# A change to a kernel

A Trainium2 kernel in Tile. Each change is traced through the code before it is run; then its result is given, and at the end why.

## The inputs

From the reference program:

~~~python
D_MODEL = 1024
BATCH = 1
SEQ = 2048
DEPTH = 1
HEAD_DIM = 64
N_MIXERS = 4
GROUP_WIDTH = D_MODEL // N_MIXERS
GROUP_HEADS = GROUP_WIDTH // HEAD_DIM
CHUNK = 128
POOL_WINDOWS = (2, 4, 8, 16)
POOL_GROUPS = len(POOL_WINDOWS)
POOL_GROUP_DIM = GROUP_WIDTH // POOL_GROUPS
WINDOW = 128
SWA_Q_HEADS = GROUP_HEADS
SWA_KV_HEADS = 2
SWA_GROUP = SWA_Q_HEADS // SWA_KV_HEADS
SB_HEADS = GROUP_HEADS
SB_BLOCK = 128
N_BUCKETS = 32
MAX_DISTANCE = 128
D_FF = ((8 * D_MODEL // 3 + 255) // 256) * 256
EPS = 1e-6
IN_SIZES = (GROUP_WIDTH, GROUP_WIDTH, GROUP_WIDTH,
            GROUP_WIDTH, SWA_KV_HEADS * HEAD_DIM, SWA_KV_HEADS * HEAD_DIM,
            GROUP_WIDTH, GROUP_WIDTH, GROUP_WIDTH)
D_IN = sum(IN_SIZES)
kernel_name = "hybrid_parallel_headgroup_trunk"
_first_inputs = setup_inputs
_narrow_inputs = setup_inputs
~~~

The reference program's inputs, by name, type and shape:

~~~text
x: float32 [1, 2048, 1024]
w_in: float32 [1, 1024, 2048]
w_out: float32 [1, 1024, 1024]
sgu_w: float32 [1, 4, 128, 128]
sgu_b: float32 [1, 4, 128]
pool_w: float32 [1, 4, 64, 64]
pool_scale: float32 [1, 256]
swa_sinks: float32 [1, 4]
rel_bias: float32 [32, 4]
mix_out_gain: float32 [1, 1024]
norm_mix: float32 [1, 1024]
norm_ffn: float32 [1, 1024]
w_gate_up: float32 [1, 1024, 5632]
w_down: float32 [1, 2816, 1024]
norm_final: float32 [1024]
~~~

## The kernel

This version passes the check below. Parts that the changes do not touch are left out, as marked.

~~~python
import math
from contextlib import ExitStack
import numpy as np
import concourse.bass as bass
import concourse.tile as tile
from concourse import mybir
F32 = mybir.dt.float32
F32R = mybir.dt.float32r
AF = mybir.ActivationFunctionType
ALU = mybir.AluOpType
PSUM = bass.MemoryType.PSUM
P = 128
T = 2048
D = 1024
KT = D // P
DFF = 2816
NF = DFF // P
HD = 64
CH = 512
NCH = T // CH
NB = T // P
SUB = 256
NS = T // SUB
# ... lines 24 to 49 left out
        rows = slice((g % 2) * HD, (g % 2) * HD + HD)
# ... lines 51 to 55 left out
def _layout(inputs):
# ... lines 57 to 79 left out
    a["pool_scale"] = f["pool_scale"]
    a["swa_sinks"] = f["swa_sinks"]
    a["rel_bias"] = f["rel_bias"]
    for n, v in _constants().items():
        a["c_" + n] = v
    return {n: np.ascontiguousarray(v) for n, v in a.items()}
# ... lines 86 to 92 stand in the diff
def _build(nc, tc, A, top):
    V, S, G = nc.vector, nc.scalar, nc.gpsimd
    def load(out, in_):
        nc.sync.dma_start(out, in_)
    const = top.enter_context(tc.tile_pool(name="const", bufs=1))
    dram = top.enter_context(tc.tile_pool(name="dram", bufs=1, space=bass.MemoryType.DRAM))
# ... lines 99 to 105 stand in the diff
    gmix = const.tile([P, KT], F32, name="gmix")
    load(gmix, A["norm_mix"])
    mhalf = const.tile([P, 16], F32, name="mhalf")
    G.memset(mhalf, -0.5)
    ident = const.tile([P, P], F32, name="ident")
    ones = const.tile([P, P], F32, name="ones")
    def rstd(out, ss, n, pool):
        k = ss.shape[-1]
        t = pool.tile([P, k], F32, name="rs_t", tag=f"rs{k}", bufs=2)
        V.tensor_scalar(t, ss, 1.0 / n, EPS, op0=ALU.mult, op1=ALU.add)
        G.tensor_tensor(out, t, mhalf[:, :k], op=ALU.pow)
    def normed(pool, x, g, out):
        ss = pool.tile([P, 1], F32, name="fss", tag="fss", bufs=2)
        S.activation(out, x, AF.Square, accum_out=ss)
        r = pool.tile([P, 1], F32, name="fr", tag="fr", bufs=2)
        rstd(r, ss, D, pool)
        V.scalar_tensor_tensor(out, x, r, g, op0=ALU.mult, op1=ALU.mult)
    psum = top.enter_context(tc.tile_pool(name="psum", bufs=2, space=PSUM))
    rx = const.tile([P, NB], F32, name="rx")
    with ExitStack() as ph1:
        c1 = ph1.enter_context(tc.tile_pool(name="c1", bufs=1, side="left"))
        sb = ph1.enter_context(tc.tile_pool(name="sb", bufs=2, side="left"))
# ... lines 128 to 135 left out
        def raw_tile(shape, name):
            if spare and name == "wraw":
                tag, n = spare.pop(0)
                return sb.tile(shape, F32, name=name, tag=tag, bufs=n)
            return pp.tile(shape, F32, name=name, tag="raw", bufs=3)
        def stats(s):
            ss = pp.tile([P, 2], F32, name="ss")
# ... lines 143 to 150 left out
            for i in range(2):
                dg = pp.tile([P, P], F32, name="dg", tag="k1")
                V.tensor_scalar(dg, ident, rx[:, 2 * s + i:2 * s + i + 1], None, op0=ALU.mult)
                nc.tensor.matmul(bc[:, i * P:(i + 1) * P], ones, dg, start=True, stop=True)
            rbc = pp.tile([P, SUB], F32, name="rbc", tag="rbc", bufs=2)
            S.copy(rbc, bc[:, :SUB])
            load(rbcd[s], rbc)
            return rbc
        def stored_stats(s):
# ... lines 160 to 177 stand in the diff
            for k in range(0, kt, per):
                raw = raw_tile([P, per, n], "wraw")
                load(raw, src[:, k:k + per])
                g = gmix[:, k0 + k:k0 + k + per].rearrange("p (k o) -> p k o", o=1).broadcast_to([P, per, n])
                V.tensor_tensor(raw, raw, g, op=ALU.mult)
                S.copy(w[:, 0, k:k + per], raw)
                eng.tensor_tensor(w[:, 1, k:k + per], raw, w[:, 0, k:k + per].bitcast(F32), op=ALU.subtract)
            return w
        banks = ["mm", "mm", "z", "z", "tr", "tr"]
        def bank_of():
            return psum.tile([P, CH], F32, name="ps", tag=banks.pop(0) if banks else "mm")
        def proj_cm(h, w):
# ... lines 190 to 196 stand in the diff
            return o
        def proj_tm(h, w, n, i):
            ps = bank_of()
# ... lines 200 to 206 stand in the diff
            return o
        def scaled(ps, rbc):
            t = pp.tile([P, SUB], F32, name="sc", tag="k1")
            V.tensor_tensor(t, ps, rbc, op=ALU.mult)
# ... lines 211 to 225 left out
        def put_v(b, src, scale=1.0):
            src = src.rearrange("p (h d) -> p h d", h=2)
# ... lines 228 to 230 left out
        def stick(c, pair, q):
            ysb = sb.tile([P, 4, 2, HD], F32, name="ysb", tag="ysb", bufs=1)
            acc = [None, None]
            carry = [[1.0] * 4 for _ in range(2)]
            def weights(h, j, i, out):
                n = P * (i + 1) if j == c else CH
                c0 = CH - n
                z = psum.tile([P, CH], F32, name="z", tag="z")
                qs = slice(i * P, (i + 1) * P)
                ks = kstack[h][:, (pair * NCH + j) % KS, :n]
                nc.tensor.matmul(z[:, :n], q[h][:, 0, qs], ks, start=True, stop=False)
                nc.tensor.matmul(z[:, :n], q[h][:, 1, qs], ks, start=False, stop=True)
# ... lines 243 to 250 stand in the diff
                        G.affine_select(out=tl[:, CH - P:CH], in_=tl[:, CH - P:CH], pattern=[[-1, P]],
                                        compare_op=ALU.is_gt, fill=fill, base=0, channel_multiplier=1)
                pr = sb.tile([P, CH + 1], F32, name="pr", tag="pr", bufs=2)
                V.tensor_tensor_scan(pr[:, c0:][:, ::-1], t[:, c0:][:, ::-1], t[:, c0:][:, ::-1],
                                     carry[h][i], op0=ALU.mult, op1=ALU.bypass)
                if j > 0:
                    carry[h][i] = sb.tile([P, 1], F32, name="cr", tag="cr", bufs=12)
                    S.copy(carry[h][i], pr[:, c0:c0 + 1])
                (G if (4 * pair + c, i) in ON_G else V).tensor_tensor(w[:, c0:], w[:, c0:], pr[:, c0 + 1:], op=ALU.mult)
                out.append(w)
            def turn(h, j, kb, wq):
                lo = kb if j == c else 0
                r = slice(lo * P, CH)
                tr = psum.tile([P, CH], F32, name="tr", tag="tr")
# ... lines 265 to 271 left out
            def values(h, j, kb, r, wt):
                vs = vstack[:, 4 * j + kb, h, :]
                first = j == c and kb == 0
                if first:
                    acc[h] = psum.tile([P, CH], F32, name="acc", tag="acc", bufs=1)
                nc.tensor.matmul(acc[h][:, r], vs, wt[:, 0, r], start=first, stop=False)
                nc.tensor.matmul(acc[h][:, r], vs, wt[:, 1, r], start=False, stop=j == 0 and kb == 3)
# ... lines 279 to 285 stand in the diff
                    nc.tensor.matmul(yp[:, i * HD:(i + 1) * HD], accs[:, i * P:(i + 1) * P], stack,
                                     start=True, stop=True)
                S.copy(ysb[:, :, h, :], yp[:, :4 * HD].rearrange("p (i d) -> p i d", d=HD))
            groups = [(h, j) for h in range(2) for j in range(c, -1, -1)]
            prev, late = None, None
            for g in groups + [None]:
                wq = []
                for i in range(4):
# ... lines 294 to 296 left out
                    if prev:
                        now = turn(*prev[0], i, prev[1])
# ... lines 299 to 311 left out
        def make_bias():
            work = raw_tile([P, D], "bwork")
            oh, rb, lh, om = work[:32, :384], work[:32, 896:900], work[:32, 768:896], work[:, 384:768]
            load(rb, A["rel_bias"])
            load(oh, A["c_onehot"])
            load(om, A["c_outside"].broadcast_to([P, 384]))
            for h in range(4):
                V.tensor_copy(lh, rb[:, h:h + 1].broadcast_to([32, P]))
                bp = psum.tile([P, CH], F32, name="bp", tag="ms", bufs=1)
                nc.tensor.matmul(bp[:, :384], lh, oh, start=True, stop=True)
                bs = raw_tile([P, 384], "bs")
                V.tensor_tensor(bs, bp[:, :384], om, op=ALU.add)
                load(biasd[h], bs)
        def mixer_c():
            sinks = fa.tile([P, 4], F32, name="sinks", bufs=1)
            load(sinks, A["swa_sinks"].broadcast_to([P, 4]))
            block = fa.tile([P, 24 * 256], F32, name="block", tag="wv", bufs=1)
# ... lines 329 to 331 left out
            et = block[:, 20 * 256:22 * 256].rearrange("p (h k) -> p h k", h=2)
            cv = block[:, 22 * 256:22 * 256 + 3 * P].rearrange("p (b d) -> p b d", b=3)
            ck = fa.tile([P, 2, P + SUB], F32R, name="ck", tag="v", bufs=1)
            for h in range(4):
# ... lines 336 to 343 stand in the diff
                return rows.rearrange("(o d) t -> o d t", o=1).broadcast_to([2, n, w])
            def swa(s):
                if s > 0:
                    V.tensor_copy(ck[:, :, 0:P], ck[:, :, SUB:].bitcast(F32))
                kr = fa.tile([P, 2, SUB], F32, name="kr", tag="ga")
                for g in range(2):
                    load(kr[:, g], both_halves(cd[s][0, g * HD:(g + 1) * HD, :]))
                S.copy(ck[:, :, P:], kr)
# ... lines 352 to 388 left out
                for i in range(2):
                    for hd in range(4):
                        S.activation(lg[:, i, hd, :], lg[:, i, hd, :], AF.Exp, bias=nm[:, i, hd:hd + 1],
                                     accum_out=su[:, i, hd:hd + 1])
                V.tensor_tensor(su, su, es, op=ALU.add)
                V.reciprocal(su, su)
                for i in range(2):
                    b = 2 * s + i
                    blocks = [1] if b == 0 else [0, 1]
                    r = slice(blocks[0] * P, 256)
                    o = bank("o")
                    for g in range(2):
                        tr = bank("trc")
                        trv = tr.rearrange("p (h k) -> p h k", h=2)
                        for hd in range(2):
                            for u in blocks:
                                nc.tensor.transpose(trv[:, hd, u * P:(u + 1) * P],
                                                    lg[:, i, 2 * g + hd, u * P:(u + 1) * P], ident)
                        S.copy(et[:, :, r], trv[:, :, r])
                        yield 0.45
                        for hd in range(2):
                            for u in blocks:
                                nc.tensor.matmul(o[:, (2 * g + hd) * HD:(2 * g + hd + 1) * HD],
                                                 et[:, hd, u * P:(u + 1) * P], cv[:, i + u, g * HD:(g + 1) * HD],
                                                 start=u == blocks[0], stop=u == 1)
                        yield 0.45
                    ob = o[:, :256].rearrange("p (h d) -> p h d", h=4)
                    sb_ = su[:, i, :].rearrange("p (h o) -> p h o", o=1).broadcast_to([P, 4, HD])
                    V.tensor_tensor(lg[:, i, 0].rearrange("p (h d) -> p h d", h=4), ob, sb_, op=ALU.mult)
                store_y(s, 512, 768, lg[:, :, 0])
            return swa
        def mixer_a():
            sgw = pp.tile([P, 4, P], F32, name="sgw", tag="cw", bufs=1)
            load(sgw, A["sgu_wT"])
            G.affine_select(out=sgw, in_=sgw, pattern=[[0, 4], [1, P]], compare_op=ALU.is_ge, fill=0.0, base=0,
                            channel_multiplier=-1)
            sgb = pp.tile([P, 4], F32, name="sgb", bufs=1)
            load(sgb, A["sgu_bT"])
            def gelu(ps, r):
                xs = fa.tile([P, 512], F32, name="xs", tag="ga")
# ... lines 429 to 436 left out
            def sgu(s, h, w):
                u = pp.tile([P, 2, 256], F32, name="u", tag="u", bufs=1)
                v = fa.tile([P, 2, 256], F32, name="v", tag="v", bufs=1)
                for i in range(2):
                    ps = proj_tm(h, w, 512, i)
                    yield 5.2
                    g = gelu(ps, rx[:, 2 * s + i:2 * s + i + 1])
                    V.tensor_copy(u[:, i, :], g[:, 0:256])
                    gv = g[:, 256:].rearrange("p (h d) -> p h d", h=4)
                    mu = pp.tile([P, 4], F32, name="mu", tag="mu")
                    V.tensor_reduce(mu, gv, axis=mybir.AxisListType.X, op=ALU.add)
                    V.tensor_scalar(mu, mu, -1.0 / HD, None, op0=ALU.mult)
                    mb = mu.rearrange("p (h o) -> p h o", o=1).broadcast_to([P, 4, HD])
                    V.tensor_tensor(gv, gv, mb, op=ALU.add)
                    sq = pp.tile([P, 256], F32, name="sq", tag="k1")
                    G.tensor_tensor(sq, g[:, 256:], g[:, 256:], op=ALU.mult)
                    vs = pp.tile([P, 4], F32, name="vs", tag="vs")
                    V.tensor_reduce(vs, sq.rearrange("p (h d) -> p h d", h=4), axis=mybir.AxisListType.X, op=ALU.add)
                    rv = pp.tile([P, 4], F32, name="rv", tag="rv")
                    rstd(rv, vs, HD, pp)
                    rb = rv.rearrange("p (h o) -> p h o", o=1).broadcast_to([P, 4, HD])
                    V.tensor_tensor(v[:, i, :].rearrange("p (h d) -> p h d", h=4), gv, rb, op=ALU.mult)
                yield 0.0
                for hd in range(4):
                    r = slice(hd * HD, (hd + 1) * HD)
                    m = psum.tile([P, CH], F32, name="m", tag="ms", bufs=1)
                    mv = m[:, :P].rearrange("p (i d) -> p i d", i=2)
                    nc.tensor.matmul(mv, sgw[:, hd, :], v[:, :, r], start=True, stop=True)
                    V.scalar_tensor_tensor(u[:, :, r], mv, sgb[:, hd:hd + 1], u[:, :, r], op0=ALU.add, op1=ALU.mult)
# ... lines 466 to 478 stand in the diff
            load(phead, A["c_head"])
            hist = [pp.tile([P, 16], F32, name=f"hist{t}", bufs=1) for t in range(2)]
            for t in range(2):
                V.memset(hist[t], 0.0)
            def pool(s, h, ws, rbc):
                yb = pp.tile([P, 2, 256], F32, name="yb", tag="u", bufs=1)
                W = SUB + 16
                for t in range(2):
                    ps = proj_cm(h, ws[t])
# ... lines 488 to 502 left out
                    for half, sm in ((0, sums[-2]), (1, sums[-1])):
                        r = slice(half * HD, half * HD + HD)
                        V.scalar_tensor_tensor(pl[r], sm[r, 16:], pinv[r, t:t + 1], xs[r, 16:],
                                               op0=ALU.mult, op1=ALU.subtract)
                        if s == 0:
                            V.tensor_tensor(pl[r, :16], sm[r, 16:32], phead[r, t, :], op=ALU.mult)
                            V.tensor_tensor(pl[r, :16], pl[r, :16], xs[r, 16:32], op=ALU.subtract)
                    o = psum.tile([P, CH], F32, name="po", tag="ms", bufs=1)
# ... lines 511 to 522 stand in the diff
                raw = ring.tile([P, D], F32, name="oraw", tag="raw", bufs=2)
                load(raw, A["w_out"][k * P:(k + 1) * P, :])
                w = ring.tile([P, 2, D], F32R, name="wo", tag="w")
                S.activation(w[:, 0], raw, AF.Copy, scale=gout[:, k:k + 1])
                V.scalar_tensor_tensor(w[:, 1], raw, gout[:, k:k + 1], w[:, 0].bitcast(F32),
# ... lines 528 to 588 stand in the diff
            due = 0.0
            for cost in main:
                due += cost * ratio
                while due > 0:
                    got = next(fill, None)
                    if got is None:
                        due = -1e9
                    else:
                        due -= got
        def tokens(s):
# ... lines 599 to 613 stand in the diff
                    if cost == 0.0:
                        break
                yield from late
                done[0] = s
                late = now
            yield from late
            done[0] = NS
        def keys_queries(n, s, h, rbc, w_k, w_q):
            half = slice((s % 2) * SUB, (s % 2 + 1) * SUB)
            stack_k(scaled(proj_cm(h, w_k), rbc), [k[:, n % KS, half] for k in kstack])
            yield 2.6
            dup_q(scaled(proj_cm(h, w_q), rbc), q[n], half)
            yield 2.6
# ... lines 627 to 653 stand in the diff
                    rbcs[s + 1] = stats(s + 1)
                if s == NS - 1:
                    w_k1 = split_w(A["w_cm"][4], "w_k")
                    w_q1 = split_w(A["w_cm"][5], "w_q")
                vt = fa.tile([P, 2, 256], F32, name="vt", tag="vt", bufs=1)
                for i in range(2):
                    ps = proj_tm(h, lambda k, u: w_v[:, u, k], 384, i)
                    r = rx[:, 2 * s + i:2 * s + i + 1]
                    put_v(2 * s + i, ps[:, 0:P], r)
                    S.activation(vt[:, i, :], ps[:, P:], AF.Copy, scale=r)
                    yield 3.9
# ... lines 665 to 723 stand in the diff
                    V.tensor_tensor(st[:, max(g - 1, 0)], proj_cm(h, w_c[g]), rbc, op=ALU.mult)
# ... lines 725 to 738 stand in the diff
        def upto(limit):
            while reached[0] < limit:
                got = next(source, None)
                if got is None:
                    return
                if isinstance(got, tuple):
# ... lines 745 to 751 stand in the diff
                pass
# ... lines 753 to 789 stand in the diff
            w = ring.tile([P, 2, D], F32R, name="fw", tag="w")
            S.copy(w[:, 0], raw)
            G.tensor_tensor(w[:, 1], raw, w[:, 0].bitcast(F32), op=ALU.subtract)
            return w
        def row_rstd(x):
            ss = fp.tile([P, 2], F32, name="fss", tag="fss")
            junk = fp.tile([P, CH], F32, name="junk", tag="sg")
# ... lines 797 to 799 left out
            r = fp.tile([P, 1], F32, name="fr", tag="fr")
            rstd(r, ss[:, 0:1], D, fp)
            return r
        def next_x(i):
            b = NT + i
            rows = x2d[b // 4][(b % 4) * P:(b % 4 + 1) * P, :]
            x = fp.tile([P, D], F32, name="h2", tag="h2")
# ... lines 807 to 817 stand in the diff
            for f in range(NF):
                ws = [fsplit(A["w_gu"][f, :, u].rearrange("p k m -> p (k m)")) for u in range(2)]
                pss = [[psum.tile([P, CH], F32, name="gu", tag=("mm", "z")[u]) for _ in range(2)] for u in range(2)]
                def gate_up(u, ns):
                    for k in range(KT):
                        sl = slice(k * P, (k + 1) * P)
# ... lines 824 to 850 left out
                if len(acts) == 2 or f == NF - 1:
                    for i in range(NT):
                        t = slice((i % 4) * P, (i % 4 + 1) * P)
                        for n in range(2):
                            cs = slice(n * CH, (n + 1) * CH)
                            ps = psum.tile([P, CH], F32, name="dn", tag="tr")
                            m = [(a[i // 4][:, ai, t], w[:, wi, cs]) for a, w in acts
                                 for ai, wi in ((0, 0), (0, 1), (1, 0))]
                            for j, (l, r) in enumerate(m):
# ... lines 860 to 866 stand in the diff
                load(gfin, A["norm_final"].broadcast_to([P, D]))
            for i in range(NT):
                r = row_rstd(xa[i])
                V.scalar_tensor_tensor(xa[i], xa[i], r, gfin, op0=ALU.mult, op1=ALU.mult)
                load(A["out"][blk * TB + i * P:blk * TB + (i + 1) * P, :], xa[i])
def kernel(**inputs):
# ... lines 873 to 876 left out
    A = {n: nc.dram_tensor("in_" + n, v.shape, mybir.dt.from_np(v.dtype), kind="ExternalInput").ap()
         for n, v in arrays.items()}
    A["out"] = nc.dram_tensor("out_0", (T, D), F32, kind="ExternalOutput").ap()
# ... lines 880 to 883 left out
~~~

## The check

Each version is built for the chip and then run in the instruction-level simulator with its race detector on. The run must end, and the outputs must be finite and agree with the reference within bounds. A version can fail by a data race, a semaphore race, a deadlock, NaN or inf, wrong values, a read of memory that it has not written, or a refusal by the build. The simulator fills memory that was never written with NaN and refuses most reads of bytes that still belong to an earlier tile. Tile gives a tile its slot at its first write; tiles of one tag take their slots in the order in which the code first writes them, while other ready work may be reordered; a deadlock over slots is found when the kernel is built.

## Change 1, to the kernel above

~~~diff
--- before.py
+++ after.py
@@ -86,7 +86,10 @@
 TB = 1024
 NT = TB // P
 KS = NCH + 1
-ON_G = [(7, 1), (7, 3)]
+ON_G = []
+LEAD = 8
+R7 = 3.0
+MIX = 0.35
 def build(nc, tc, A):
     with ExitStack() as top:
         _build(nc, tc, A, top)
@@ -99,7 +102,7 @@
     yd = [dram.tile([SUB, D], F32, name=f"yd{s}") for s in range(NS)]
     vd = [dram.tile([CH, 256], F32, name=f"vd{c}") for c in range(NCH)]
     x2d = [dram.tile([CH, D], F32, name=f"x2d{c}") for c in range(NCH)]
-    hn = [dram.tile([P, D], F32, name=f"hn{i}") for i in range(NT)]
+    hn = [dram.tile([P, D], F32, name=f"hn{i}") for i in range(NB)]
     biasd = dram.tile([4, P, 384], F32, name="biasd")
     cd = [dram.tile([3, P, SUB], F32, name=f"cd{s}") for s in range(NS)]
     rbcd = [dram.tile([P, SUB], F32, name=f"rbcd{s}") for s in range(NS)]
@@ -160,18 +163,19 @@
             rbc = pp.tile([P, SUB], F32, name="rbc", tag="rbc", bufs=2)
             load(rbc, rbcd[s])
             return rbc
-        def make_h(s, on_v=()):
+        def make_h(s, half, on_v=False):
             tok = slice(s * SUB, (s + 1) * SUB)
+            xr = raw_tile([P, 4, SUB], "xr")
+            load(xr, A["xT"][half * CH:(half + 1) * CH, tok].rearrange("(k p) t -> p k t", p=P))
             out = []
-            for q in range(2):
-                xr = raw_tile([P, 4, SUB], "xr")
-                load(xr, A["xT"][q * CH:(q + 1) * CH, tok].rearrange("(k p) t -> p k t", p=P))
-                h = pp.tile([P, 4, 2, SUB], F32R, name="h", tag="h", bufs=4)
-                S.copy(h[:, :, 0], xr)
-                (V if q in on_v else G).tensor_tensor(h[:, :, 1], xr, h[:, :, 0].bitcast(F32), op=ALU.subtract)
+            for k in (0, 2):
+                h = pp.tile([P, 2, 2, SUB], F32R, name="h", tag="h", bufs=6)
+                S.copy(h[:, :, 0], xr[:, k:k + 2])
+                (V if on_v else G).tensor_tensor(h[:, :, 1], xr[:, k:k + 2], h[:, :, 0].bitcast(F32),
+                                                 op=ALU.subtract)
                 out.append(h)
             return out
-        def split_w(src, name, tag="w", bufs=4, eng=G, k0=0, step=KT):
+        def split_w(src, name, tag="w", bufs=5, eng=G, k0=0, step=KT):
             _, kt, n = src.shape
             w = (fa if tag == "wv" else pp).tile([P, 2, kt, n], F32R, name=name, tag=tag, bufs=bufs)
             per = min(kt, D // n, step)
@@ -190,7 +194,7 @@
             ps = bank_of()
             o = ps[:, :SUB]
             for k in range(KT):
-                hk = h[k // 4][:, k % 4]
+                hk = h[k // 2][:, k % 2]
                 nc.tensor.matmul(o, w[:, 0, k], hk[:, 0], start=k == 0, stop=False)
                 nc.tensor.matmul(o, w[:, 0, k], hk[:, 1], start=False, stop=False)
                 nc.tensor.matmul(o, w[:, 1, k], hk[:, 0], start=False, stop=k == KT - 1)
@@ -200,7 +204,7 @@
             o = ps[:, :n]
             t = slice(i * P, (i + 1) * P)
             for k in range(KT):
-                hk = h[k // 4][:, k % 4, :, t]
+                hk = h[k // 2][:, k % 2, :, t]
                 nc.tensor.matmul(o, hk[:, 0], w(k, 0), start=k == 0, stop=False)
                 nc.tensor.matmul(o, hk[:, 0], w(k, 1), start=False, stop=False)
                 nc.tensor.matmul(o, hk[:, 1], w(k, 0), start=False, stop=k == KT - 1)
@@ -243,8 +247,7 @@
                 t = tfix[tcount[0] % 2]
                 tcount[0] += 1
                 S.activation(t[:, c0:CH], z[:, :n], AF.Sigmoid, scale=-0.125)
-                spare_q = pair == 1 and c == NCH - 1 and i == 3
-                w = sb.tile([P, CH], F32, name="s", tag="dq" if spare_q else "s", bufs=4 if spare_q else 6)
+                w = sb.tile([P, CH], F32, name="s", tag="s", bufs=6)
                 S.activation(w[:, c0:], z[:, :n], AF.Sigmoid, scale=0.125)
                 if j == c:
                     for tl, fill in ((t, 1.0), (w, 0.0)):
@@ -279,7 +282,7 @@
                 if j == 0 and kb == 3:
                     finish(h)
             def finish(h):
-                accs = sb.tile([P, CH], F32, name="accs", tag="accs", bufs=1)
+                accs = sb.tile([P, CH], F32, name="accs", tag="s", bufs=6)
                 S.copy(accs, acc[h])
                 yp = psum.tile([P, CH], F32, name="yp", tag="acc", bufs=1)
                 for i in range(4):
@@ -336,8 +339,7 @@
                 flat = biasd[h].rearrange("p j -> (p j)")
                 load(bias[:, h, :], flat[127:127 + P * 383].rearrange("(p j) -> p j", j=383)[:, :256])
             def bank(name):
-                tag, n = {"z": (("mm", 2), ("z", 2)), "trc": (("ms", 1), ("ms", 1)),
-                          "o": (("mm", 2), ("acc", 1))}[name][alone[0]]
+                tag, n = {"z": ("mm", 2), "trc": ("ms", 1), "o": ("mm", 2)}[name]
                 return psum.tile([P, CH], F32, name=name, tag=tag, bufs=n)
             def both_halves(rows):
                 n, w = rows.shape
@@ -466,13 +468,14 @@
                 store_y(s, 0, 256, u)
             return sgu
         def mixer_b():
-            cw = pp.tile([P, 4, P], F32, name="cw", tag="cw", bufs=1)
-            poolw, pscale = cw[:, 0:2], cw[:, 2:4]
+            poolw = pp.tile([P, 2, P], F32, name="poolw", bufs=1)
             V.memset(poolw, 0.0)
             for g in range(4):
                 r = slice((g % 2) * HD, (g % 2) * HD + HD)
                 load(poolw[r, g // 2, r], A["pool_w"][g])
-            load(pscale.rearrange("p t d -> p (t d)"), A["pool_scale"].broadcast_to([P, 256]))
+            pscale = pp.tile([P, 2 * P], F32, name="pscale", tag="k1")
+            load(pscale, A["pool_scale"].broadcast_to([P, 256]))
+            V.tensor_tensor(poolw, poolw, pscale.rearrange("p (t d) -> p t d", t=2), op=ALU.mult)
             pinv = pp.tile([P, 2], F32, name="pinv", bufs=1)
             load(pinv, A["c_inv"])
             phead = pp.tile([P, 2, 16], F32, name="phead", bufs=1)
@@ -511,12 +514,10 @@
                     for i in range(2):
                         nc.tensor.matmul(o[:, i * P:(i + 1) * P], pl[:, i * P:(i + 1) * P], poolw[:, t, :],
                                          start=True, stop=True)
-                    sc = pscale[:, t].rearrange("p (o d) -> p o d", o=1).broadcast_to([P, 2, P])
-                    V.tensor_tensor(yb[:, :, t * P:(t + 1) * P], o[:, :SUB].rearrange("p (i d) -> p i d", i=2), sc,
-                                    op=ALU.mult)
+                    S.copy(yb[:, :, t * P:(t + 1) * P], o[:, :SUB].rearrange("p (i d) -> p i d", i=2))
                 store_y(s, 256, 512, yb)
             return pool
-        def load_wo():
+        def load_wo(ring):
             gout = ring.tile([P, KT], F32, name="gout", bufs=1)
             load(gout, A["mix_out_gain"])
             for k in range(KT):
@@ -528,61 +529,78 @@
                                        op0=ALU.mult, op1=ALU.subtract)
                 wo.append(w)
                 yield
-        def split_T(src, dst, banks=(("tr", 2), ("tr", 2))):
+        def turned(src, dst, bank):
+            tag, n = bank
+            tr = psum.tile([P, CH], F32, name="ytr", tag=tag, bufs=n)
+            for k in range(4):
+                nc.tensor.transpose(tr[:, k * P:(k + 1) * P], src[:, k * P:(k + 1) * P], ident)
+            trv = tr.rearrange("p (k t) -> p k t", k=4)
+            S.copy(dst[:, :, 0, :], trv)
+            V.tensor_tensor(dst[:, :, 1, :], trv, dst[:, :, 0, :].bitcast(F32), op=ALU.subtract)
+        def fill_h(pool, i, b, banks):
+            x = pool.tile([P, D], F32, name="h2", tag="h2")
+            load(x, hn[b])
             for half in range(2):
-                tag, n = banks[half]
-                tr = psum.tile([P, CH], F32, name="ytr", tag=tag, bufs=n)
-                for k in range(4):
-                    kk = half * 4 + k
-                    nc.tensor.transpose(tr[:, k * P:(k + 1) * P], src[:, kk * P:(kk + 1) * P], ident)
-                trv = tr.rearrange("p (k t) -> p k t", k=4)
-                S.copy(dst[half][:, :, 0, :], trv)
-                V.tensor_tensor(dst[half][:, :, 1, :], trv, dst[half][:, :, 0, :].bitcast(F32), op=ALU.subtract)
-        def halves(hT, i):
-            return [hT[:, half * 4:half * 4 + 4, :, i * P:(i + 1) * P] for half in range(2)]
-        def out_proj(op, wo, hT):
-            def prepare(b):
-                y = op.tile([P, D], F32, name="y", tag="y")
-                load(y, yd[b // 2][(b % 2) * P:(b % 2 + 1) * P, :])
-                xr = op.tile([P, D], F32, name="xres", tag="xres")
-                load(xr, A["x"][b * P:(b + 1) * P, :])
-                ss = op.tile([P, 4], F32, name="oss", tag="oss")
-                junk = psum.tile([P, CH], F32, name="junk", tag="tr")
-                for m in range(4):
-                    S.activation(junk[:, :256], y[:, m * 256:(m + 1) * 256], AF.Square, accum_out=ss[:, m:m + 1])
-                r = op.tile([P, 4], F32, name="orr", tag="orr")
+                turned(x[:, half * CH:(half + 1) * CH], hT[:, half * 4:half * 4 + 4, :, i * P:(i + 1) * P], banks[half])
+        def out_proj(op, wo, gffn, yT_tile):
+            def prepare(b, half):
+                y = op.tile([P, CH], F32, name="y", tag="y", bufs=4)
+                load(y, yd[b // 2][(b % 2) * P:(b % 2 + 1) * P, half * CH:(half + 1) * CH])
+                yT = yT_tile(b)
+                ss = op.tile([P, 2], F32, name="oss", tag="oss")
+                for m in range(2):
+                    S.activation(yT[:, 2 * m:2 * m + 2, 0, :], y[:, m * 256:(m + 1) * 256].rearrange("p (k t) -> p k t", k=2),
+                                 AF.Square, accum_out=ss[:, m:m + 1])
+                r = op.tile([P, 2], F32, name="orr", tag="orr")
                 rstd(r, ss, 256, op)
-                for m in range(4):
+                for m in range(2):
                     V.tensor_scalar(y[:, m * 256:(m + 1) * 256], y[:, m * 256:(m + 1) * 256], r[:, m:m + 1], None,
                                     op0=ALU.mult)
-                yT = [op.tile([P, 4, 2, P], F32R, name="yT", tag="yT", bufs=3) for _ in range(2)]
-                split_T(y, yT)
-                return y, xr, yT
-            def finish(b, y, xr):
-                load(x2d[b // 4][(b % 4) * P:(b % 4 + 1) * P, :], xr)
-                if b < TB // P:
-                    normed(op, xr, gffn, y)
-                    split_T(y, halves(hT, b))
-            yield -NS
-            ready = prepare(0)
+                turned(y, yT, ("tr", 2))
+                return yT
+            def start(b):
+                xr = op.tile([P, D], F32, name="xres", tag="xres", bufs=1)
+                load(xr, A["x"][b * P:(b + 1) * P, :])
+                return xr
+            def half_k(b, pss, yT, half):
+                for n in range(2):
+                    cs = slice(n * CH, (n + 1) * CH)
+                    for k in range(4):
+                        w = wo[half * 4 + k]
+                        first, last = half == 0 and k == 0, half == 1 and k == 3
+                        nc.tensor.matmul(pss[n], yT[:, k, 0, :], w[:, 0, cs], start=first, stop=False)
+                        nc.tensor.matmul(pss[n], yT[:, k, 0, :], w[:, 1, cs], start=False, stop=False)
+                        nc.tensor.matmul(pss[n], yT[:, k, 1, :], w[:, 0, cs], start=False, stop=last)
+                    yield 2.75
+            yield -1
+            y0 = prepare(0, 0)
             for b in range(NB):
-                y, xr, yT = ready
+                pss = [psum.tile([P, CH], F32, name="ops", tag="mm") for _ in range(2)]
+                xr = start(b)
+                yield from half_k(b, pss, y0, 0)
+                if b == NB - 4:
+                    yield None
+                y1 = prepare(b, 1)
+                yield 0.45
                 if b + 1 < NB:
                     if (b + 1) % 2 == 0:
-                        yield (b + 1) // 2 - NS
-                    ready = prepare(b + 1)
-                    yield 0.9
-                for half in range(2):
-                    cs = slice(half * CH, (half + 1) * CH)
-                    ps = psum.tile([P, CH], F32, name="ops", tag="mm")
-                    for k in range(KT):
-                        yk = yT[k // 4][:, k % 4]
-                        nc.tensor.matmul(ps, yk[:, 0, :], wo[k][:, 0, cs], start=k == 0, stop=False)
-                        nc.tensor.matmul(ps, yk[:, 0, :], wo[k][:, 1, cs], start=False, stop=False)
-                        nc.tensor.matmul(ps, yk[:, 1, :], wo[k][:, 0, cs], start=False, stop=k == KT - 1)
-                    V.tensor_tensor(xr[:, cs], ps, xr[:, cs], op=ALU.add)
-                    yield 5.5
-                finish(b, y, xr)
+                        yield -1 - (b + 1) // 2
+                    y0 = prepare(b + 1, 0)
+                    yield 0.45
+                yield from half_k(b, pss, y1, 1)
+                for n in range(2):
+                    V.tensor_tensor(xr[:, n * CH:(n + 1) * CH], pss[n], xr[:, n * CH:(n + 1) * CH], op=ALU.add)
+                load(x2d[b // 4][(b % 4) * P:(b % 4 + 1) * P, :], xr)
+                if b < NT:
+                    ss = op.tile([P, 2], F32, name="oss", tag="oss")
+                    for n in range(2):
+                        junk = op.tile([P, CH], F32, name="junk", tag="y", bufs=4)
+                        S.activation(junk, xr[:, n * CH:(n + 1) * CH], AF.Square, accum_out=ss[:, n:n + 1])
+                    V.tensor_tensor(ss[:, 0:1], ss[:, 0:1], ss[:, 1:2], op=ALU.add)
+                    r = op.tile([P, 1], F32, name="xrs", tag="xrs")
+                    rstd(r, ss[:, 0:1], D, op)
+                    V.scalar_tensor_tensor(xr, xr, r, gffn, op0=ALU.mult, op1=ALU.mult)
+                    load(hn[b], xr)
         def new_q():
             return [sb.tile([P, 2, CH], F32R, name="dq", tag="dq", bufs=4) for _ in range(2)]
         def merge(main, fill, ratio):
@@ -599,15 +617,13 @@
             return slice(s * SUB, (s + 1) * SUB), slice((s % 2) * SUB, (s % 2 + 1) * SUB)
         fps = ExitStack()
         fas = ExitStack()
-        fa = fas.enter_context(tc.tile_pool(name="feeda", bufs=2, side="right", reuse_waits="tile"))
+        fa = fas.enter_context(tc.tile_pool(name="feeda", bufs=2, side="left", reuse_waits="tile"))
         pp = fps.enter_context(tc.tile_pool(name="feed", bufs=2, side="right", reuse_waits="tile"))
         q, vts = {}, {}
-        done, alone, projected = [0], [0], [0]
+        done = [0]
         def attend(swa):
             late = iter(())
             for s in range(NS):
-                while projected[0] <= s:
-                    yield 0.1
                 now = swa(s)
                 for cost in now:
                     yield cost
@@ -627,27 +643,25 @@
         def feed():
             yield ("chunk", 0)
             spare.extend([("dq", 4)] * 4 + [("wt", 2)] * 2)
-            hs = {0: make_h(0, (1,))}
+            h = make_h(0, 0) + make_h(0, 1, True)
             w_k = split_w(A["w_cm"][0], "w_k", eng=V, step=4)
             w_q = split_w(A["w_cm"][1], "w_q", eng=V)
             load(ident, A["c_ident"])
             load(ones, A["c_ones"])
             rbcs = {0: stats(0)}
             w_v = split_w(A["w_v"], "w_v", "wv", 1)
-            w_b = [split_w(A["w_cm"][2 + t], f"w_b{t}", eng=V) for t in range(2)]
+            w_c = [split_w(A["w_cm"][6 + t], f"w_c{t}", eng=V) for t in range(3)]
             spare.clear()
             load(stack, A["c_stack"])
             q[0] = new_q()
-            pool = mixer_b()
             for s in range(NS):
                 c = s // 2
                 half = slice((s % 2) * SUB, (s % 2 + 1) * SUB)
                 if s % 2 == 0 and c > 0:
                     yield ("chunk", c)
                     q[c] = new_q()
-                hs[(s + 1) % NS] = make_h((s + 1) % NS)
+                nh = make_h((s + 1) % NS, 0)
                 yield 0.5
-                h = hs.pop(s) if s else hs.pop(0)
                 rbc = rbcs.pop(s)
                 yield from keys_queries(c, s, h, rbc, w_k, w_q)
                 if s + 1 < NS:
@@ -665,59 +679,6 @@
                 load(vd[c][half, :].rearrange("(b p) d -> p b d", p=P), vt)
                 if s == NS - 1:
                     w_a = [split_w(A["w_a"][:, 0:6], "w_a", "wv", 1)]
-                yield from pool(s, h, w_b, rbc)
-                if s == 3:
-                    make_bias()
-            w_a.append(split_w(A["w_a"][:, 6:8], "w_a", k0=6))
-            w_c = [split_w(A["w_cm"][6], "w_c")]
-            sgu = mixer_a()
-            def wa(k, u):
-                return w_a[k // 6][:, u, k % 6]
-            def load_v(c):
-                vts[c] = fa.tile([P, 4, P], F32, name="vt", tag="vt", bufs=1)
-                load(vts[c], vd[c][:, 0:P].rearrange("(b p) d -> p b d", p=P))
-            late = [iter(())]
-            def gate(s):
-                now = sgu(s, hs[s], wa)
-                for cost in now:
-                    yield cost
-                    if cost == 0.0:
-                        break
-                yield from late[0]
-                late[0] = now
-            yield ("chunk", NCH)
-            q[NCH] = new_q()
-            hs[1] = make_h(1)
-            yield 0.5
-            load_v(0)
-            yield from keys_queries(NCH, 0, hs[0], stored_stats(0), w_k1, w_q1)
-            yield from keys_queries(NCH, 1, hs[1], stored_stats(1), w_k1, w_q1)
-            for s in range(2):
-                yield from gate(s)
-                hs.pop(s)
-                hs[s + 2] = make_h(s + 2)
-                yield 0.5
-            for s in (2, 3):
-                yield from gate(s)
-            for c in range(1, NCH):
-                yield ("chunk", NCH + c)
-                q[NCH + c] = new_q()
-                load_v(c)
-                for s in (2 * c, 2 * c + 1):
-                    yield from keys_queries(NCH + c, s, hs.pop(s), stored_stats(s), w_k1, w_q1)
-                    n = (s + 2) % NS
-                    hs[n] = make_h(n)
-                    yield 0.5
-                if c + 1 < NCH:
-                    for s in (2 * c + 2, 2 * c + 3):
-                        yield from gate(s)
-            yield from late[0]
-            yield ("chunk", 2 * NCH)
-            w_c += [split_w(A["w_cm"][6 + g], "w_c") for g in (1, 2)]
-            sw.append(attend(mixer_c()))
-            for s in range(NS):
-                h = hs.pop(s)
-                rbc = stored_stats(s)
                 for g in range(3):
                     if g < 2:
                         st = pp.tile([P, g + 1, SUB], F32, name="st", tag=("k1", "u")[g], bufs=2 - g)
@@ -725,14 +686,46 @@
                     yield 2.6
                     if g != 1:
                         load(cd[s][g - g // 2:g + 1].rearrange("g p t -> p g t"), st)
-                    for _ in range({4: 3, 5: 3, 6: 3}.get(s, 0) if not alone[0] else 0):
-                        cost = next(sw[0])
-                        if cost:
-                            yield cost
-                projected[0] = s + 1
-                if s + 2 < NS:
-                    hs[s + 2] = make_h(s + 2)
+                h = nh + make_h((s + 1) % NS, 1)
+                if s == 3:
+                    make_bias()
+            w_b = [split_w(A["w_cm"][2 + t], f"w_b{t}") for t in range(2)]
+            w_a.append(split_w(A["w_a"][:, 6:8], "w_a", k0=6))
+            sgu = mixer_a()
+            pool = mixer_b()
+            def wa(k, u):
+                return w_a[k // 6][:, u, k % 6]
+            def load_v(c):
+                vts[c] = fa.tile([P, 4, P], F32, name="vt", tag="vt", bufs=1)
+                load(vts[c], vd[c][:, 0:P].rearrange("(b p) d -> p b d", p=P))
+            for s in range(NS):
+                c = s // 2
+                if s % 2 == 0:
+                    yield ("chunk", NCH + c)
+                    q[NCH + c] = new_q()
+                    load_v(c)
+                rbc = stored_stats(s)
+                if s + 1 < NS:
+                    nh = make_h(s + 1, 0)
                     yield 0.5
+                last = s == NS - 1
+                if not last:
+                    yield from keys_queries(NCH + c, s, h, rbc, w_k1, w_q1)
+                gate = sgu(s, h, wa)
+                for cost in gate:
+                    yield cost
+                    if cost == 0.0:
+                        break
+                if last:
+                    sw.append(attend(mixer_c()))
+                    yield from keys_queries(NCH + c, s, h, rbc, w_k1, w_q1)
+                    yield from gate
+                    for _ in range(LEAD):
+                        yield next(sw[0])
+                yield from pool(s, h, w_b, rbc)
+                yield from gate
+                if not last:
+                    h = nh + make_h(s + 1, 1)
         sw = []
         source = feed()
         reached = [0]
@@ -745,7 +738,7 @@
                     reached[0] = got[1]
                 else:
                     yield got
-        ratios = (38 / 10.8, 38 / 21.6, 38 / 32.4, 52 / 43.2, 31 / 10.8, 31 / 21.6, 1.0, 1.0)
+        ratios = (38 / 10.8, 38 / 21.6, 38 / 32.4, 42 / 43.2, 42 / 10.8, 42 / 21.6, 42 / 32.4, R7)
         for n in range(2 * NCH):
             c, pair = n % NCH, n // NCH
             for _ in upto(n + 1):
@@ -753,37 +746,75 @@
             if pair:
                 for i in range(4):
                     put_v(4 * c + i, vts[c][:, i, :])
-            merge(stick(c, pair, q[n]), upto(n + 2 if n < 6 else 99), ratios[n])
-        ph1.close()
-        alone[0] = 1
-        ring = top.enter_context(tc.tile_pool(name="ring", bufs=8, side="left", reuse_waits="tile"))
-        wo = []
-        rows = load_wo()
+            if n < 2 * NCH - 1:
+                merge(stick(c, pair, q[n]), upto(n + 2), ratios[n])
         for _ in upto(99):
-            next(rows, None)
-            for _ in range(3):
-                next(sw[0])
-        for _ in rows:
             pass
         fps.close()
-        with tc.tile_pool(name="ph3", bufs=2, side="right", reuse_waits="tile") as p3:
-            fh = top.enter_context(tc.tile_pool(name="fh", bufs=1, side="left", reuse_waits="tile"))
-            hT = fh.tile([P, KT, 2, TB], F32R, name="hT", tag="hT")
-            gffn = fh.tile([P, D], F32, name="gffn", tag="g")
-            load(gffn, A["norm_ffn"].broadcast_to([P, D]))
-            need = 0
-            for cost in out_proj(p3, wo, hT):
-                if cost < 0.0:
-                    need = int(cost) + NS + 1
-                    while done[0] < need:
-                        next(sw[0], None)
+        ring = top.enter_context(tc.tile_pool(name="ring", bufs=8, side="right", reuse_waits="tile"))
+        out = ExitStack()
+        p3 = out.enter_context(tc.tile_pool(name="ph3", bufs=2, side="right", reuse_waits="tile"))
+        gf = sb.tile([P, D], F32, name="gf", tag="dq", bufs=4)
+        load(gf, A["norm_ffn"].broadcast_to([P, D]))
+        wo = []
+        late_pool = []
+        def yT_tile(b):
+            if b <= NB - 4:
+                return ring.tile([P, 4, 2, P], F32R, name="yT", tag="raw", bufs=2)
+            return late_pool[0].tile([P, 4, 2, P], F32R, name="yT", tag="yT", bufs=4)
+        def mixed():
+            for _ in load_wo(ring):
+                for _ in range(4):
+                    yield next(sw[0])
+            for cost in out_proj(p3, wo, gf, yT_tile):
+                if cost is None:
+                    yield None
+                elif cost < 0:
+                    while done[0] < -cost:
+                        yield next(sw[0])
                 else:
-                    due = cost * 0.35
+                    yield cost
+                    due = cost * MIX
                     while due > 0:
-                        due -= next(sw[0], 1e9)
+                        got = next(sw[0], 1e9)
+                        due -= got
+                        if got < 1e9:
+                            yield got
+        def before_hold():
+            for cost in tail:
+                if cost is None:
+                    held[0] = 1
+                    return
+                yield cost
+        held = [0]
+        tail = mixed()
+        merge(stick(NCH - 1, 1, q[2 * NCH - 1]), before_hold(), ratios[-1])
+        if not held[0]:
+            for _ in before_hold():
+                pass
+        for _ in sw[0]:
+            pass
         fas.close()
+        ph1.close()
+        fh = top.enter_context(tc.tile_pool(name="fh", bufs=1, side="left", reuse_waits="tile"))
+        hT = fh.tile([P, KT, 2, TB], F32R, name="hT", tag="hT")
+        gffn = fh.tile([P, D], F32, name="gffn", tag="g")
+        load(gffn, A["norm_ffn"].broadcast_to([P, D]))
+        with tc.tile_pool(name="ph4", bufs=2, side="left", reuse_waits="tile") as p4:
+            late_pool.append(p4)
+            todo = list(range(NT))
+            due = 0.0
+            for cost in tail:
+                due += cost
+                while todo and due > 3.5:
+                    i = todo.pop(0)
+                    fill_h(p4, i, i, (("z", 2), ("z", 2)))
+                    due -= 4.0
+            for i in todo:
+                fill_h(p4, i, i, (("z", 2), ("z", 2)))
+        out.close()
     with ExitStack() as ph4:
-        fp = ph4.enter_context(tc.tile_pool(name="fp", bufs=2, side="right", reuse_waits="tile"))
+        fp = ph4.enter_context(tc.tile_pool(name="fp", bufs=2, side="left", reuse_waits="tile"))
         def fsplit(src):
             raw = ring.tile([P, D], F32, name="fraw", tag="raw", bufs=2)
             load(raw, src)
@@ -807,11 +838,7 @@
             load(x, rows)
             r = row_rstd(x)
             V.scalar_tensor_tensor(x, x, r, gffn, op0=ALU.mult, op1=ALU.mult)
-            load(hn[i], x)
-        def next_h(i):
-            x = fp.tile([P, D], F32, name="h2", tag="h2")
-            load(x, hn[i])
-            split_T(x, halves(hT, i), (("acc", 1), ("ms", 1)))
+            load(hn[b], x)
         for blk in range(T // TB):
             xa = []
             acts = []
@@ -860,7 +887,7 @@
                                 nc.tensor.matmul(ps, l, r, start=j == 0, stop=j == len(m) - 1)
                             V.tensor_tensor(xa[i][:, cs], ps, xa[i][:, cs], op=ALU.add)
                         if f == NF - 1 and blk == 0:
-                            next_h(i)
+                            fill_h(fp, i, NT + i, (("acc", 1), ("ms", 1)))
                     acts = []
             if blk == 0:
                 gfin = fh.tile([P, D], F32, name="gfin", tag="g")
~~~

### Trace

1. Hunks in order.
- Constants: `ON_G = []` sends all stick products to VectorE; `LEAD`, `R7`, `MIX` are new. `hn` grows to NB DRAM tiles.
- `make_h(s, half, on_v)`: two h tiles [P,2,2,SUB] per call, tag "h", bufs 6. `split_w`: tag "w", bufs 5. `proj_cm`/`proj_tm`: index `h[k // 2][:, k % 2]`.
- stick: all w in tag "s" (6), and `accs` joins that tag.
- `bank`: "z" and "o" use "mm", "trc" uses "ms".
- `mixer_b`: poolw in its own tile, pscale folded in through tag "k1"; the po evacuation becomes `S.copy(yb, ...)`.
- `load_wo(ring)`, `turned`, `fill_h`, and a new `out_proj` by halves, with yT in ring "raw" and later in p4.
- Pools: fa moves left; ring and p3 go right; fh, p4 and fp go left.
- feed: the first loop does mixer c's projections; the second does keys/queries, gate and pool per s.
- Driver: new ratios, the n = 7 stick merged with `mixed()`, and a hold at `NB - 4`.

2. h tiles. The first loop holds four tiles for s, and `nh = make_h((s + 1) % NS, 0)` adds two, making 6 of 6. `make_h((s + 1) % NS, 1)` then takes the first two slots of the old h, whose last readers (`proj_cm(h, w_c[g])`) come earlier in the code. At s=7 the index wraps to 0, which is what the second loop starts with. Each tile has 2*2*256 elements and `h[k // 2]` runs 0..3. Indices and slots agree.

3. Tag "w". w_k, w_q and w_c0..2 make 5. At s=7, w_k1 and w_q1 take the slots of w_k and w_q after that trip's `keys_queries`. w_b0 and w_b1 then take w_c0 and w_c1, and w_a's tail (2*2*512 = 2048 elements, equal to 2*8*128) takes w_c2. Five again, each after the former reader.

4. poolw. The memset is followed by four block loads and then the multiply by pscale, in place. Column d of poolw scales output column d, so folding the scale into the weight gives the same product. `S.copy` reads PSUM and writes SBUF, a legal pair for ScalarE.

5. Does `accs` in tag "s" block? It is written in `finish`, after the values of each head's last group. It needs only an older w slot, whose turns do not depend on accs or on later w. Lines 299 to 311 are left out, but no dependence from older turns to accs is printed.

6. out_proj and "mm" (2 banks). pss(b) holds both banks while swa steps ask for "mm" through `bank("z")` and `bank("o")`. Release of pss(b) needs `prepare(b, 1)`, which reads yd[b//2]. `yield -1` and `yield -1 - (b + 1) // 2` force done >= b//2 + 1 before pss(b) is written, so that swa is earlier in the code and needs nothing from pss(b). At b=12 the hold leaves only pieces of swa(7) outstanding, and yT for b=12 comes from ring (`b <= NB - 4`), not from memory under fa. No cycle there.

7. `next(sw[0])` without a default inside `mixed`: b=11 asks for done >= 7, which is set before swa(7)'s remaining yields. b=13 asks for 8, and by then `for _ in sw[0]: pass` has run. No stray StopIteration on that path.

8. Last trip of the second loop. `mixer_c()` takes tag "wv" after both `proj_tm` calls of the gate; ck (tag "v") is first written in swa, after `yield from gate`. Those orders hold for s=7. Lines 352 to 388 are left out.

9. Trips s = 0..6 of the second loop. The gate runs to its `yield 0.0`: `u = pp.tile([P, 2, 256], F32, name="u", tag="u", bufs=1)` has been written by `V.tensor_copy(u[:, i, :], g[:, 0:256])` for i = 0, 1. Then comes `yield from pool(s, h, w_b, rbc)`, and only afterwards `yield from gate`. Does pool share anything with the suspended gate?

10. It does, twice. `yb = pp.tile([P, 2, 256], F32, name="yb", tag="u", bufs=1)` needs the one "u" slot. u is still needed by the rest of the gate: `V.scalar_tensor_tensor(u[:, :, r], mv, ..., u[:, :, r], ...)` for four heads, then `store_y(s, 0, 256, u)`. That alone could be resolved by running the gate's remainder before yb's write, since later ready work may be reordered.

11. Is that remainder ready? Each head needs `m = psum.tile([P, CH], F32, name="m", tag="ms", bufs=1)`. In pool, `o = psum.tile([P, CH], F32, name="po", tag="ms", bufs=1)` takes the same single bank, and by code order po(t=0) and po(t=1) are first written before m(hd=0). One tag's first writes keep code order, so m cannot pass po.

12. Run by hand at s=0:
- u occupies the "u" slot.
- The matmul writes po(t=0) in the "ms" bank.
- `S.copy(yb[:, :, 0:128], ...)` needs "u", so it waits for u's release.
- u's release waits for the gate's four multiplies, hence for m(0).
- m(0) waits behind po(t=0) and po(t=1) in "ms".
- po(t=0) is released only by that same `S.copy`.

The circle closes: yb → u → m → "ms" → po → yb. No engine speed alters it.

13. Did the former order contain this? There the gate's late part was interleaved with the next gate's front. u(s+1) waited for u(s), but that front takes its banks from `bank_of` and not from "ms", so the late part could run first. pool belonged to an earlier loop, with no gate suspended. The new interleaving puts po into the path. At s=7 `yield from gate` precedes pool and the circle is absent, but s=0 is met long before.

14. Remaining places. gf takes a "dq" slot after stick n=6 is wholly traced, and its readers (b < NT) precede `ph1.close()`. The pools close in stack order on each side. No full space total can be formed from the printed lines.

15. Weighing: the steps on numbers, shapes and ordering show no wrong value. The cycle of step 12 is certain on every schedule and concerns slots, so it should appear as the kernel is built. The forecast is a deadlock over "u" and "ms" at the first trip of the second loop.

Verdict before the run: it deadlocks (chance of passing: 4 in 100).

### Result

The version deadlocked.

~~~text
DeadlockException: Deadlock detected!
Tile block_7088 (needed by I-7090, InstDMACopy from kernel.py::99) is waiting for a slot of tag 'wv' of pool 'feeda' (bufs=1); all of that tag's slots are held by w_a_3141.
Tile h_4578 (needed by I-4579, InstTensorCopy from kernel.py::173) is waiting for a slot of tag 'h' (without tag= or offset=, a tile's tag is its name) of pool 'feed' (bufs=6); all of that tag's slots are held by h_3345, h_3348, h_3992, h_3995, h_4002, h_4005.
Tile xr_5006 (needed by I-5007, InstDMACopy from kernel.py::99) is waiting for a slot of tag 'raw' of pool 'feed' (bufs=3); all of that tag's slots are held by xr_4576, xr_4612, xr_4996.
Tile rbc_5004 (needed by I-5005, InstDMACopy from kernel.py::99) is waiting for a slot of tag 'rbc' (without tag= or offset=, a tile's tag is its name) of pool 'feed' (bufs=2); all of that tag's slots are held by rbc_3998, rbc_4610.
Tile yb_3783 (needed by I-3877, InstTensorCopy from kernel.py::517) is waiting for a slot of tag 'u' of pool 'feed' (bufs=1); all of that tag's slots are held by u_3535.
Tile pnx_3961 (needed by I-3962, InstTensorTensor from kernel.py::502) is waiting for a slot of tag 'v' of pool 'feeda' (bufs=1); all of that tag's slots are held by v_3536.
Tile ps_4169 (needed by I-4170, InstMatmult from kernel.py::208) is waiting for a slot of tag 'mm' of pool 'psum' (bufs=2); all of that tag's slots are held by ps_4016, ps_4096.
If the tiles on a line above must be live at the same time, raise bufs= for their tag or give some of them another tag.
  line 907, in kernel: with tile.TileContext(nc, **TCKW) as tc:
~~~

## Trying a fix

Step 12 found the circle: `yb_3783` waits behind `u_3535` and the gate's `m` behind `po`. `pnx_3961` behind `v_3536` is a second circle. At s=7, `ck`, also tag `v`, would hold `pnx` likewise, so `LEAD` must follow pool.

~~~diff
--- before.py
+++ after.py
@@ -720,10 +720,10 @@
                     sw.append(attend(mixer_c()))
                     yield from keys_queries(NCH + c, s, h, rbc, w_k1, w_q1)
-                    yield from gate
+                yield from gate
+                yield from pool(s, h, w_b, rbc)
+                if last:
                     for _ in range(LEAD):
                         yield next(sw[0])
-                yield from pool(s, h, w_b, rbc)
-                yield from gate
-                if not last:
+                else:
                     h = nh + make_h(s + 1, 1)
         sw = []
~~~

The gate's multiplies now precede `po`, `pnx` and `yb`, so `u` and `v` are released by earlier code; pool(7) also ends before `ck` is written. No tile grows. The risk lies in what the first deadlock hid: left-out tags of `swa` against `vts[3]`, and `pss` against the `mm` banks around the hold. These cannot be counted fully, but a pass is more likely than not. Chance of passing: 72 in 100.

The patched version passed the check.

The run confirms the reordering and excludes a hidden second fault in the check; the patched version was not run on a chip. The patch cures the fault, and gives up the placing of `pool` ahead of the gate's late part and the place of the `LEAD` steps. The second circle, and the one at s=7, guess at left-out readers of `pnx`. The move of `LEAD` was not tested alone.

## Why change 1 failed

The deciding rule comes from the check's description: tiles of one tag are first written in code order. So in the single "ms" bank `po` precedes the `m` of a gate that is resumed later.

In the first kernel `pool` ran in the earlier loop, with no gate suspended, so "u", "v" and "ms" were never shared in this way.

On a chip. The build stops while the instructions are being ordered, so no program exists and nothing reaches a chip.

The trace in hindsight. Steps 9 to 12 decided it, and they hold for "u" and "ms". The message prints the waits for "u" and "v" but none for "ms"; that link is read from the code.

Step 10 is false in "It does, twice": the message gives a third shared tag, "v". The line that writes `pnx` is left out, so this could not be read from the page.

Step 5 (lines 299 to 311) and step 8 (lines 352 to 388) rested partly on left-out lines, as did step 13's account of the gate's front, since part of `gelu` is not printed. The first run was refused on leaving the `TileContext`, when the code had been traced to its end, so it bears out step 7, but it could not settle step 6 or the slot of `gf` in step 14; the patched version ran to its end, so the tail, the pools' order and the space total hold in the check.

Steps 8 and 13 clear s=7 too soon. In the failing version the `LEAD` steps of `swa` write `ck` (tag "v", one slot) before `pool` writes `pnx` in that tag, and later `swa` steps still read `ck` while their `trc` tiles stand behind `po` in "ms". That is likely a circle, since the reader of `pnx` is not printed. The patched version avoids it by running `pool` before the `LEAD` steps; no run tested that circle alone.

To carry over. When a generator is suspended holding a tile and other code is moved before its resumption, list the tags that both use and whose slots may run out. Then check whether the resumed part needs a later tile of a tag that the moved code writes first, and whose tiles it can write or free only through the held slot.
